# A change to a kernel

A Trainium2 kernel in Tile. Each change is traced through the code before it is run; then its result is given, and at the end why.

## The inputs

From the reference program:

~~~python
D_MODEL = 1024
BATCH = 1
SEQ = 1024
DEPTH = 1
N_MEM = 256
HEAD_DIM = 64
ATTN_WIDTH = D_MODEL // 2
CONV_WIDTH = D_MODEL // 4
XATTN_WIDTH = D_MODEL // 4
N_ATTN_HEADS = ATTN_WIDTH // HEAD_DIM
N_XATTN_HEADS = 4
XATTN_HEAD_DIM = XATTN_WIDTH // N_XATTN_HEADS
MIX_WIDTH = ATTN_WIDTH + CONV_WIDTH + XATTN_WIDTH
IN_PROJ_WIDTH = 3 * ATTN_WIDTH + 3 * CONV_WIDTH + XATTN_WIDTH
DILATED_PATTERNS = ((128, 1), (512, 4), (2048, 16))
CONV_K = 3
D_FF = 4 * D_MODEL
ROPE_THETA = 10000.0
EPS = 1e-6
NEG_INF = -1e30
kernel_name = "hybrid_dilated_attn_shortconv_memxattn_block"
_drawn_inputs = setup_inputs
def setup_inputs(seed: int = 0) -> dict:
    key = jax.random.key(seed)
    ks = jax.random.split(key, 20)
    f32 = jnp.float32
    def w(k, shape, fan_in):
        return jax.random.normal(k, shape, f32) * (fan_in ** -0.5)
    def gain(k, width):
        return 1.0 + 0.05 * jax.random.normal(k, (DEPTH, width), f32)
    x = jax.random.normal(ks[0], (BATCH, SEQ, D_MODEL), f32)
    mem = jax.random.normal(ks[1], (BATCH, N_MEM, D_MODEL), f32)
    offset = jax.random.randint(ks[2], (BATCH, 1), 0, 1024, dtype=jnp.int32)
    positions = offset + jnp.arange(SEQ, dtype=jnp.int32)[None, :]
    return {
        "x": x,
        "mem": mem,
        "positions": positions,
        "g_pre_mix": gain(ks[3], D_MODEL),
        "g_mem": gain(ks[4], D_MODEL),
        "w_in": w(ks[5], (DEPTH, D_MODEL, IN_PROJ_WIDTH), D_MODEL),
        "w_mem_kv": w(ks[6], (DEPTH, D_MODEL, 2 * XATTN_WIDTH), D_MODEL),
        "conv_w": w(ks[7], (DEPTH, CONV_K, CONV_WIDTH), CONV_K),
        "g_attn_out": gain(ks[8], ATTN_WIDTH),
        "g_conv_out": gain(ks[9], CONV_WIDTH),
        "g_xattn_out": gain(ks[10], XATTN_WIDTH),
        "w_out": w(ks[11], (DEPTH, MIX_WIDTH, D_MODEL), MIX_WIDTH),
        "g_post_mix": gain(ks[12], D_MODEL),
        "g_pre_mlp": gain(ks[13], D_MODEL),
        "w_up": w(ks[14], (DEPTH, D_MODEL, D_FF), D_MODEL),
        "w_down": w(ks[15], (DEPTH, D_FF, D_MODEL), D_FF),
        "g_post_mlp": gain(ks[16], D_MODEL),
    }
def setup_inputs(seed=0):
    import zlib
    import numpy as np
    out = dict(_drawn_inputs(seed))
    spreads = {}
    factors = {'g_conv_out': 3.235, 'g_xattn_out': 2.943}
    for name, (base, spread) in spreads.items():
        noise = np.random.default_rng([zlib.crc32(name.encode()), seed]).standard_normal(out[name].shape)
        drawn = base * np.exp(spread * noise) if base else spread * noise
        out[name] = __import__('jax').numpy.asarray(drawn.astype(out[name].dtype))
    for name, factor in factors.items():
        out[name] = (out[name] * factor).astype(out[name].dtype)
    return out
~~~

## The kernel

This version passes the check below. Parts that the changes do not touch are left out, as marked.

~~~python
import math
from contextlib import ExitStack
import numpy as np
import concourse.bass as bass
import concourse.tile as tile
from concourse import mybir
from concourse._compat import with_exitstack
F = mybir.dt.float32
R = mybir.dt.float32r
I = mybir.dt.int32
AF = mybir.ActivationFunctionType
OP = mybir.AluOpType
PE, ACT, DVE, POOL = (getattr(mybir.EngineType, n) for n in ("PE", "Activation", "DVE", "Pool"))
AX = mybir.AxisListType
PSUM = bass.MemoryType.PSUM
DRAM = bass.MemoryType.DRAM
S = 1024
D = 1024
NS = S // 128
KT = D // 128
FF = 4 * D
NM = 256
EPS = 1e-6
BIG = 1e30
TWO_PI = float(np.float32(2.0 * math.pi))
def turns_chunks():
    from fractions import Fraction
    pi = Fraction(31415926535897932384626433832795028841971693993751, 10 ** 49)
    rest = 1 / (2 * pi)
    out = []
    for n in range(5):
        unit = Fraction(1, 2 ** (14 + 12 * n))
        q = rest // unit
        out.append(float(q * unit))
        rest -= q * unit
    return out
@with_exitstack
def hybrid_block(ctx, tc, x, mem, positions, g_pre_mix, g_mem, w_in, w_mem_kv, conv_w, g_attn_out,
# ... lines 39 to 43 left out
    def pool(name, bufs=1, space=None, side="left"):
        kw = {"space": space} if space is not None else {"side": side, "reuse_waits": "tile"}
        return tc.tile_pool(name=name, bufs=bufs, **kw)
# ... lines 47 to 51 left out
    y_d = dram.tile([S, D], F, name="y_d")
    x1_d = dram.tile([S, D], F, name="x1_d")
    def stage(cols=1024, name="stage"):
        return stg.tile([128, cols], F, name=name, tag="stage")
    def bank(tag, bufs, cols=512):
        return ps.tile([128, cols], F, name=tag, tag=tag, bufs=bufs)
    def mm_bank(cols=512):
        return bank("mm", 2, cols)
    def pt_bank():
        return bank("pt", 2)
    def s_bank():
        return bank("sc", 2)
    def ot_bank():
        return bank("ot", 1)
    def tp_bank():
        return bank("tp", 1)
    def copy(o, i, scale=1.0):
        nc.scalar.activation(o, i, AF.Copy, scale=scale)
    def lo_part(lo, src, hi, scale=None):
        if scale is None:
            nc.vector.tensor_sub(lo, src, hi.bitcast(F))
        else:
            nc.vector.scalar_tensor_tensor(lo, src, scale, hi.bitcast(F), op0=OP.mult, op1=OP.subtract)
    def split(hi, lo, src):
        copy(hi, src)
        lo_part(lo, src, hi)
    def mm3(o, a_hi, a_lo, b_hi, b_lo, first, last):
        nc.tensor.matmul(o, a_hi, b_hi, start=first, stop=False)
        nc.tensor.matmul(o, a_hi, b_lo, start=False, stop=False)
        nc.tensor.matmul(o, a_lo, b_hi, start=False, stop=last)
    ident = consts.tile([128, 128], F, name="ident")
    half_neg = consts.tile([128, 1], F, name="half_neg")
    nc.vector.memset(half_neg, -0.5)
    def bcast_load(dst, src_row, n):
        nc.sync.dma_start(dst, bass.AP(tensor=src_row.tensor, offset=src_row.offset, ap=[[0, 128], [1, n]]))
    def gain(src):
        g = gpool.tile([128, 1024], F, name="gain", tag="gain")
        bcast_load(g, src[0], 1024)
        return g
    def rstd(ss, width):
        n = ss.shape[1]
        ms = small.tile([128, n], F, name="ms", tag="ms")
        widths = width if isinstance(width, (list, tuple)) else [width] * n
        i = 0
        while i < n:
            k = i
            while k < n and widths[k] == widths[i]:
                k += 1
            nc.vector.tensor_scalar(ms[:, i:k], ss[:, i:k], 1.0 / widths[i], EPS, op0=OP.mult, op1=OP.add)
            i = k
        r = small.tile([128, n], F, name="rstd", tag="rstd")
        nc.gpsimd.tensor_tensor(r, ms, half_neg.to_broadcast([128, n]), op=OP.pow)
        return r
    def mean_eps(ss, width):
        e = small.tile([128, 1], F, name="mse", tag="mse", bufs=8)
        nc.vector.tensor_scalar(e, ss, 1.0 / width, EPS, op0=OP.mult, op1=OP.add)
        return e
    def rstd2(ss, width, e):
        ms = small.tile([128, 1], F, name="ms", tag="ms")
        nc.vector.tensor_scalar(ms, ss, 1.0 / width, e, op0=OP.mult, op1=OP.add)
        r = small.tile([128, 1], F, name="rstd", tag="rstd")
        nc.gpsimd.tensor_tensor(r, ms, half_neg, op=OP.pow)
        return r
    def sumsq(acc, src, cols):
        sq = junk.tile([128, 1024], mybir.dt.bfloat16, name="sq", tag="sq")
        nc.scalar.activation(sq[:, :cols], src, AF.Square, accum_out=acc)
    def norm_to(o, src, g, r):
        nc.vector.scalar_tensor_tensor(o, src, r, g, op0=OP.mult, op1=OP.mult)
    def transpose_split(src, hi, lo, col, quads=(0, 1), bank=None):
        for q in quads:
            t = (bank or pt_bank)()
            for i in range(4):
                k = 4 * q + i
                nc.tensor.transpose(t[:, i * 128:(i + 1) * 128], src[:, k * 128:(k + 1) * 128], ident)
            v = t.rearrange("p (k s) -> p k s", k=4)
            split(hi[:, 4 * q:4 * q + 4, col:col + 128], lo[:, 4 * q:4 * q + 4, col:col + 128], v)
# ... lines 128 to 131 left out
    hh = ph.tile([128, KT, S], R, name="hh")
    hl = ph.tile([128, KT, S], R, name="hl")
    apool = ExitStack()
    ac = apool.enter_context(pool("aconst", 1))
    kv = apool.enter_context(pool("kv", 1))
    rp = apool.enter_context(pool("rope", 2))
    pp = apool.enter_context(pool("probs", 1))
    order = [7, 6, 5, 4, 3, 2, 1, 0]
    U, L = slice(0, 64), slice(64, 128)
    NSETS, NP, NT = 5, 4, 3
    pos = kv.tile([NS, 128], I, name="pos", tag="QK", bufs=5)
    extra = kv.tile([128, 256], F, name="extra", tag="QK", bufs=5)
    ones, posf = extra[:1, :128], extra[:NS, 128:]
    invf = ac.tile([128, 32], F, name="invf")
    taps = consts.tile([128, 2, 3], F, name="taps")
    first = consts.tile([128, 1], F, name="first")
    nc.scalar.activation(first, half_neg, AF.Square)
    cos = ac.tile([128, NS, 32], F, name="cos")
    sin = ac.tile([128, NS, 32], F, name="sin")
    XT = {}
    tokens = [x[st * 128:(st + 1) * 128] for st in order] + [mem[t * 128:(t + 1) * 128] for t in range(2)]
    def load_x(n):
        XT[n] = stage(name="xt")
        nc.sync.dma_start(XT[n], tokens[n])
    def load_w(src, c0s, width, n_kt, get=None, later=None, engines=None, lows=None, between={}):
        even = len(c0s) == 3 and c0s[2] - c0s[1] == c0s[1] - c0s[0] > 0
        cols = width * len(c0s)
        engines = engines or [nc.gpsimd]
        res = []
        for k0 in range(0, KT, n_kt):
            raw = get() if get else stage(name="wraw")
            rv = raw[:, :n_kt * cols].rearrange("p (k c) -> p k c", k=n_kt)
            if even:
                step = c0s[1] - c0s[0]
                rows = src[k0 * 128:(k0 + n_kt) * 128, :3 * step].rearrange("(k p) (i c) -> p k i c", p=128, i=3)
                for k in range(n_kt):
                    nc.sync.dma_start(rv[:, k].rearrange("p (i c) -> p i c", i=3),
                                      rows[:, k, :, c0s[0]:c0s[0] + width])
                    between.get(k0 + k, lambda: None)()
            for i, c0 in enumerate(c0s if not even else ()):
                nc.sync.dma_start(rv[:, :, i * width:(i + 1) * width],
                                  src[k0 * 128:(k0 + n_kt) * 128, c0:c0 + width].rearrange(
                                      "(k p) c -> p k c", p=128))
            for k in range(n_kt):
                wt = []
                res.append(wt)
                def cut(rv=rv, k=k, wt=wt, eng=engines[(k0 + k) % len(engines)]):
                    wt.append(pw.tile([128, 384], R, name="wh", tag="wh", bufs=8))
                    wt.append(pw.tile([128, 384], R, name="wl", tag="wl", bufs=8))
                    copy(wt[0][:, :cols], rv[:, k])
                    def low():
                        eng.tensor_sub(wt[1][:, :cols], rv[:, k], wt[0][:, :cols].bitcast(F))
                    if lows is None:
                        low()
                    else:
                        lows.append(low)
                if later is None:
                    cut()
                else:
                    later.append(cut)
        return res
    def load_w_in(j, **kw):
        return load_w(w_in, [128 * j, 512 + 128 * j, 1024 + 128 * j], 128, 2, **kw)
    ROUND = 1.5 * 2.0 ** 23
    def tables():
        def part(pool_, name, tag, bufs):
            return pool_.tile([128, NS, 32], F, name=name, tag=tag, bufs=bufs)
        A, A2 = part(pp, "tabA", "YT", 2), part(pp, "tabA2", "YT", 2)
        T, Ff = part(pp, "tabT", "yo", 1), part(pp, "tabF", "tmp", 1)
        A1 = rp.tile([128, NS, 32], R, name="tabA1", tag="ra", bufs=1)
        Ii = rp.tile([128, NS, 32], I, name="tabI", tag="rb", bufs=1)
        pf = ac.tile([128, NS], F, name="pf")
        v = nc.vector
        a1 = A1.bitcast(F)
        c = turns_chunks()
        full = [128, NS, 32]
        yield v.tensor_copy(posf, pos)
        t = s_bank()
        nc.tensor.transpose(t[:, :NS], posf, ident[:NS, :NS])
        yield v.tensor_copy(pf, t[:, :NS])
        yield v.tensor_mul(A, pf[:, :, None].to_broadcast(full), invf[:, None, :].to_broadcast(full))
        yield v.tensor_copy(A1, A)
        yield v.tensor_sub(A2, A, a1)
        yield v.tensor_scalar(T, a1, c[4], None, op0=OP.mult)
        for a, k in ((A2, 3), (a1, 3), (A2, 2)):
            yield v.scalar_tensor_tensor(T, a, c[k], T, op0=OP.mult, op1=OP.add)
        for a, k in ((a1, 2), (A2, 1), (a1, 1), (A2, 0), (a1, 0)):
            yield v.tensor_scalar(Ii, a, c[k], None, op0=OP.mult)
            yield v.scalar_tensor_tensor(Ff, a, c[k], Ii, op0=OP.mult, op1=OP.subtract)
            yield v.tensor_add(T, T, Ff)
        def reduce():
            v = nc.vector
            for o, shift in ((sin, 0.0), (cos, 0.25)):
                if shift:
                    v.tensor_scalar(T, T, shift, None, op0=OP.add)
                v.tensor_scalar(Ff, T, ROUND, ROUND, op0=OP.add, op1=OP.subtract)
                v.tensor_sub(o, T, Ff)
                v.tensor_scalar(o, o, 0.5, -0.5, op0=OP.min, op1=OP.max)
        reduces.append(reduce)
    reduces = []
    mt_h, mt_l = [], []
    def x_sums(n):
        ss = small.tile([128, 1], F, name="ss", tag="ss")
        sumsq(ss, XT[n], 1024)
        RS[n] = rstd(ss, D)
    def x_norm(n):
        norm_to(XT[n], XT[n], g_tok[n // NS], RS[n])
    def x_turn(n, q):
        t = pt_bank()
        for i in range(4):
            k = 4 * q + i
            nc.tensor.transpose(t[:, i * 128:(i + 1) * 128], XT[n][:, k * 128:(k + 1) * 128], ident)
        v = t.rearrange("p (k s) -> p k s", k=4)
        if n < NS:
            cl = slice(order[n] * 128, (order[n] + 1) * 128)
            split(hh[:, 4 * q:4 * q + 4, cl], hl[:, 4 * q:4 * q + 4, cl], v)
        else:
            if n == NS:
                mt_h.append(pp.tile([128, 4, 256], R, name="mth", tag="P", bufs=NP))
                mt_l.append(pp.tile([128, 4, 256], R, name="mtl", tag="P", bufs=NP))
            cl = slice((n - NS) * 128, (n - NS + 1) * 128)
            split(mt_h[q][:, :, cl], mt_l[q][:, :, cl], v)
    RS = {}
    XT[0] = stage(name="xt")
    for q in range(2):
        nc.sync.dma_start(XT[0][:, q * 512:(q + 1) * 512], tokens[0][:, q * 512:(q + 1) * 512])
    row = kv.tile([128, S], F, name="g_row", tag="QK", bufs=NSETS)
    nc.sync.dma_start(row[:1], g_pre_mix)
    nc.vector.memset(ones, 1.0)
    g_tok = {0: ac.tile([128, S], F, name="g_pre", tag="bias")}
    def load_gain(n, dst, src):
        g_tok[n] = dst
        bcast_load(dst, src[0], 1024)
    def small_loads():
        nc.sync.dma_start(pos, positions[0].rearrange("(t p) -> t p", p=128))
        nc.sync.dma_start(invf, bass.AP(tensor=invf_in.tensor, offset=invf_in.offset, ap=[[0, 128], [1, 32]]))
    cuts, lows = [], []
    wj = load_w_in(0, get=lambda: pp.tile([128, 1024], F, name="P", tag="P", bufs=NP), later=cuts, lows=lows,
                   engines=[nc.vector, nc.gpsimd],
                   between={0: lambda: nc.sync.dma_start(ident, ident_in), 4: lambda: load_x(1), 7: small_loads})
    QT, VT = {}, {}
    def rope(p, st, eng=None, where=None):
        eng = eng or nc.vector
        qk = p[:, :256].rearrange("p (a b) -> p a b", b=32)
        wa, wb = where or ((rp, "ra"), (rp, "rb"))
        A, B = (t.tile([128, 8, 32], F, name=tag, tag=tag, bufs=1) for t, tag in (wa, wb))
        eng.tensor_mul(A, qk, cos[:, st, None, :].to_broadcast([128, 8, 32]))
        eng.tensor_mul(B, qk, sin[:, st, None, :].to_broadcast([128, 8, 32]))
        q = rp.tile([128, 2, 128], F, name="qk", tag="qk", bufs=3)
        av = A.rearrange("p (a h) b -> p a h b", h=2)
        bv = B.rearrange("p (a h) b -> p a h b", h=2)
        qv = q.rearrange("p t (a h b) -> p (t a) h b", h=2, b=32)
        eng.tensor_sub(qv[:, :, 0], av[:, :, 0], bv[:, :, 1])
        eng.tensor_add(qv[:, :, 1], av[:, :, 1], bv[:, :, 0])
        return q
    def proj_steps(j, c, w):
        V, q, banks = [], {}, {}
        def mms(i, k0, k1):
            st = 2 * c + i
            if k0 == 0:
                banks[i] = mm_bank()
                if not V:
                    V.append(kv.tile([128, 2, 2, 128], R, name="V", tag="V", bufs=NSETS))
                    VT[j, c] = V[0]
            p = banks[i]
            for k in range(k0, k1):
                a, b = hh[:, k, st * 128:(st + 1) * 128], hl[:, k, st * 128:(st + 1) * 128]
                mm3(p[:, :384], a, b, w[k][0], w[k][1], k == 0, k == KT - 1)
            if k1 == KT:
                q[i] = rope(p, st)
                v = p[:, 256:384].rearrange("p (h e) -> p h e", h=2)
                split(V[0][:, i, :, 0:64], V[0][:, i, :, 64:128], v)
        def turn():
            tp = tp_bank()
            for t in range(2):
                for i in range(2):
                    nc.tensor.transpose(tp[:, t * 256 + i * 128:t * 256 + (i + 1) * 128], q[i][:, t], ident)
            QT[j, c] = qk_parts(tp)
        steps = []
        cost = 2 * 3 * 160
        if c < 0:
            for k0 in range(0, KT, 2):
                for i in (1, 0):
                    steps.append((cost, lambda i=i, k0=k0: mms(i, k0, k0 + 2)))
        else:
            for i in (1, 0):
                for k0 in range(0, KT, 2):
                    steps.append((cost, lambda i=i, k0=k0: mms(i, k0, k0 + 2)))
        return steps, (4 * 107, turn)
    def run(steps):
        for _, f in steps:
            f()
    def with_cuts(steps, cuts):
        cut = [(0, lambda a=a: [f() for f in a]) for a in [cuts[k:k + 2] for k in range(0, KT, 2)]]
        res = cut[:1]
        for n, step in enumerate(steps):
            res += cut[n + 1:n + 2] + [step]
        return res
    def ahead(f, *args):
        with tc.high_priority(10):
            f(*args)
    def weave(main, fill):
        tm, tf = sum(c for c, _ in main), sum(c for c, _ in fill)
        dm = df = 0.0
        n = 0
        for c, f in main:
            while n < len(fill) and df * tm <= dm * tf:
                fill[n][1]()
                df += fill[n][0]
                n += 1
            f()
            dm += c
        run(fill[n:])
    def hi_lo(T, t):
        copy(T[U, 0], t[U])
        copy(T[L, 1], t[L])
        lo_part(T[L, 0], t[U], T[U, 0])
        lo_part(T[U, 1], t[L], T[L, 1])
    def qk_parts(t, copy=copy):
        T = kv.tile([128, 2, 2, 256], R, name="QK", tag="QK", bufs=NSETS)
        hi_lo(T, t.rearrange("p (n c) -> p n c", n=2))
        K = kv.tile([128, 2, 256], R, name="KS", tag="KS", bufs=NSETS)
        copy(K[U], T[L, :, 1].bitcast(F))
        copy(K[L], T[U, :, 1].bitcast(F))
        return T, K
    def scores(o, q, k, ks):
        nc.tensor.matmul(o, q, k, start=True, stop=False)
        nc.tensor.matmul(o, q, ks, start=False, stop=True)
    def pt_parts(t, n):
        th = pp.tile([128, 512], R, name="th", tag="th", bufs=NT)
        tl = pp.tile([128, 512], R, name="tl", tag="tl", bufs=NT)
        split(th[:, :n], tl[:, :n], t[:, :n])
        return th, tl
    def combine(YT, ot, h):
        a, b = (slice(0, 64), slice(64, 128)) if h == 0 else (slice(64, 128), slice(0, 64))
        tmp = pp.tile([128, 256], F, name="tmp", tag="tmp", bufs=1)
        copy(tmp[a], ot[b, h * 256:(h + 1) * 256])
        nc.vector.tensor_add(YT[a], ot[a, h * 256:(h + 1) * 256], tmp[a])
    def y_store(YT, den, c, e0):
        rd = small.tile([128, 4], F, name="rd", tag="rd")
        nc.vector.reciprocal(rd, den)
        tp = tp_bank()
        for i in range(2):
            nc.tensor.transpose(tp[:, i * 128:(i + 1) * 128], YT[:, i * 128:(i + 1) * 128], ident)
        yo = pp.tile([128, 256], F, name="yo", tag="yo", bufs=1)
        nc.vector.tensor_mul(yo.rearrange("p (a b) -> p a b", b=64),
                             tp[:, :256].rearrange("p (a b) -> p a b", b=64),
                             rd[:, :, None].to_broadcast([128, 4, 64]))
        nc.sync.dma_start(y_d[c * 256:(c + 1) * 256, e0:e0 + 128].rearrange("(i p) e -> p i e", p=128),
                          yo.rearrange("p (i e) -> p i e", i=2))
    def head_steps(j, c, h, shared):
        P = [None, None]
        def qk(i):
            qb = 2 * c + i
            nk = (qb + 1) * 128
            if "den" not in shared:
                shared["den"] = small.tile([128, 4], F, name="den", tag="den")
            den = shared["den"]
            p = pp.tile([128, 1024], F, name="P", tag="P", bufs=NP)
# ... lines 391 to 393 left out
            for b0 in range(0, nk, 512):
                s = s_bank()
                n = min(512, nk - b0)
                for k0 in range(0, n, 256):
                    T, K = QT[j, (b0 + k0) // 256]
# ... lines 399 to 401 left out
                m = small.tile([128, 1], F, name="m", tag="m")
                nc.vector.tensor_tensor_reduce(out=p[:, b0:b0 + n], in0=s[:, :n], in1=bias[:, off + b0:off + b0 + n],
                                               op0=OP.add, op1=OP.min, scale=-0.125, scalar=mi, accum_out=m)
            nc.scalar.activation(p[:, :nk], p[:, :nk], AF.Exp, scale=-1.0, bias=m,
                                 accum_out=den[:, 2 * i + h:2 * i + h + 1])
            P[i] = p
        parts = {}
        def turn(kp):
            t = pt_bank()
            blocks = [(0, 0), (0, 1), (1, 0), (1, 1)] if kp < c else [(0, 0), (0, 1), (1, 1)]
            for n, (kb, i) in enumerate(blocks):
                col = (2 * kp + kb) * 128
                nc.tensor.transpose(t[:, n * 128:(n + 1) * 128], P[i][:, col:col + 128], ident)
            parts[kp] = pt_parts(t, 128 * len(blocks))
        def pv(kp):
            if kp == 0 and h == 0:
                shared["ot"] = ot_bank()
                shared["YT"] = pp.tile([128, 256], F, name="YT", tag="YT", bufs=2)
            o = shared["ot"][:, h * 256:(h + 1) * 256]
            V = VT[j, kp]
            for n, b in enumerate(parts[kp]):
                nc.tensor.matmul(o, V[:, 0, h], b[:, 0:256], start=(kp == 0 and n == 0), stop=False,
                                 skip_group_check=True)
            for n, b in enumerate(parts[kp]):
                if kp == c:
                    nc.tensor.matmul(o[:, 128:256], V[:, 1, h], b[:, 256:384], start=False, stop=(n == 1),
                                     skip_group_check=True)
                else:
                    nc.tensor.matmul(o, V[:, 1, h], b[:, 256:512], start=False, stop=False,
                                     skip_group_check=True)
            if kp == c:
                combine(shared["YT"], shared["ot"], h)
        A = [(220 * (c + 1), lambda i=i: ahead(qk, i)) for i in range(2)]
        B = []
        for kp in range(c + 1 + 2):
            if kp <= c:
                B.append((428 if kp < c else 321, lambda kp=kp: turn(kp)))
            if kp >= 2:
                B.append((428, lambda kp=kp: pv(kp - 2)))
        return A, B
    def spread(B, A):
        n = len(B)
        return B[:1] + A[:1] + B[1:(n + 1) // 2] + A[1:] + B[(n + 1) // 2:] if n > 1 else A + B
    RAW, W = {}, {}
    def raw_mms(n, k0):
        st = order[n]
        c, i = divmod(st, 2)
        if k0 == 0:
            W[n] = mm_bank()
            if i:
                VT[0, c] = kv.tile([128, 2, 2, 128], R, name="V", tag="V", bufs=NSETS)
                RAW[c] = pp.tile([128, 2, 256], F, name="qkraw", tag="th" if c % 2 else "tl", bufs=NT)
        p = W[n]
        for k in range(k0, k0 + 2):
            a, b = hh[:, k, st * 128:(st + 1) * 128], hl[:, k, st * 128:(st + 1) * 128]
            mm3(p[:, :384], a, b, wj[k][0], wj[k][1], k == 0, k == KT - 1)
        if k0 + 2 == KT:
            copy(RAW[c][:, i], p[:, :256])
            v = p[:, 256:384].rearrange("p (h e) -> p h e", h=2)
            split(VT[0, c][:, i, :, 0:64], VT[0, c][:, i, :, 64:128], v)
    RQ = {}
    def rope0(n):
        c, i = divmod(order[n], 2)
        if i:
            RQ[c, i] = rope(RAW[c][:, i], order[n])
        else:
            RQ[c, i] = rope(RAW[c][:, i], order[n], nc.gpsimd, ((pp, "yo"), (pp, "tmp")))
    def turn0(c):
        tp = s_bank()
        for t in range(2):
            for i in range(2):
                nc.tensor.transpose(tp[:, t * 256 + i * 128:t * 256 + (i + 1) * 128], RQ[c, i][:, t], ident)
        QT[0, c] = qk_parts(tp)
    def table_steps(n):
        for _ in range(n):
            next(tab, None)
    with tc.manual_schedule(engines={ACT, DVE, POOL, PE}):
        ss = small.tile([128, 2], F, name="ss2", tag="ss2")
        for q in range(2):
            sumsq(ss[:, q:q + 1], XT[0][:, q * 512:(q + 1) * 512], 512)
        s1 = small.tile([128, 1], F, name="s1", tag="s1")
        nc.vector.tensor_add(s1, ss[:, 0:1], ss[:, 1:2])
        r = rstd(s1, D)
        tab = tables()
        for q in range(2):
            cl = slice(q * 512, (q + 1) * 512)
            b = s_bank()
            nc.tensor.matmul(b, ones, row[:1, cl], start=True, stop=True)
            copy(g_tok[0][:, cl], b)
            norm_to(XT[0][:, cl], XT[0][:, cl], g_tok[0][:, cl], r)
        def cut(n=1):
            for _ in range(n):
                cuts.pop(0)()
        def low(n=1):
            for _ in range(n):
                lows.pop(0)()
        cut(2)
        low(2)
        x_turn(0, 0)
        cut()
        low()
        x_turn(0, 1)
        cut()
        low()
        raw_mms(0, 0)
        cut(2)
        low(2)
        raw_mms(0, 2)
        cut()
        x_sums(1)
        low()
        cut()
        low()
        load_x(2)
        load_x(3)
        load_x(4)
        table_steps(3)
        x_norm(1)
        raw_mms(0, 4)
        x_turn(1, 0)
        x_sums(2)
        table_steps(2)
        raw_mms(0, 6)
        x_turn(1, 1)
        x_norm(2)
        x_sums(3)
        for n in range(1, NS):
            if n + 4 < NS + 2:
                load_x(n + 4)
            if n == 4:
                load_gain(1, kv.tile([128, S], F, name="g_mem", tag="QK", bufs=NSETS), g_mem)
            if n == 6:
                cuts = []
                wm = load_w(w_mem_kv, [0], 256, 4, later=cuts, engines=[nc.gpsimd, nc.gpsimd, nc.gpsimd, nc.vector])
            raw_mms(n, 0)
            x_turn(n + 1, 0)
            table_steps(2)
            if n == 5:
                for o in (sin, cos):
                    nc.scalar.activation(o, o, AF.Sin, scale=TWO_PI)
            raw_mms(n, 2)
            x_turn(n + 1, 1)
            if n + 2 < NS + 2:
                x_norm(n + 2)
            if n == 4:
                reduces[0]()
            table_steps(2)
            raw_mms(n, 4)
            if n + 3 < NS + 2:
                x_sums(n + 3)
            table_steps(2)
            for m in {5: (0, 1), 6: (2, 3), 7: (4, 5)}.get(n, ()):
                rope0(m)
            raw_mms(n, 6)
            if n >= 6:
                turn0(9 - n)
        for f in cuts[:2]:
            f()
        bias = ac.tile([128, S], F, name="bias", tag="bias")
        nc.sync.dma_start(bias, bias_in)
        x_turn(NS + 1, 0)
        for f in cuts[2:4]:
            f()
        x_turn(NS + 1, 1)
        rope0(6)
        rope0(7)
        for f in cuts[4:]:
            f()
        turn0(1)
        cuts = []
        wv = load_w(w_mem_kv, [256], 256, 4, later=cuts)
        turn0(0)
    with tc.manual_schedule(engines={ACT, DVE, POOL}):
        KM, VM = [], []
        b = [mm_bank() for _ in range(2)]
        for k in range(KT):
            for pr in range(2):
                c0 = pr * 128
                mm3(b[pr][:, :256], wm[k][0][:, c0:c0 + 128], wm[k][1][:, c0:c0 + 128], mt_h[k // 4][:, k % 4],
                    mt_l[k // 4][:, k % 4], k == 0, k == KT - 1)
            cuts[k]()
        bv = [pt_bank() for _ in range(2)]
        for k in range(KT):
            for t in range(2):
                mm3(bv[t][:, :256], mt_h[k // 4][:, k % 4, t * 128:(t + 1) * 128],
                    mt_l[k // 4][:, k % 4, t * 128:(t + 1) * 128], wv[k][0][:, :256], wv[k][1][:, :256],
                    k == 0, k == KT - 1)
        for pr in range(2):
            T = kv.tile([128, 2, 1, 256], R, name="KM", tag="KM", bufs=2)
            hi_lo(T, b[pr][:, None, :256])
            K = kv.tile([128, 2, 256], R, name="KMS", tag="KMS", bufs=2)
            copy(K[U], T[L, :, 0].bitcast(F))
            copy(K[L], T[U, :, 0].bitcast(F))
            KM.append((T, K))
        for t in range(2):
            vm = kv.tile([128, 4, 128], R, name="VM", tag="VM", bufs=2)
            split(vm[:, :, 0:64], vm[:, :, 64:128], bv[t][:, :256].rearrange("p (h e) -> p h e", h=4))
            VM.append(vm)
    late = []
    def pair_windows(j):
        tasks = [(c, h) for c in (3, 2, 1, 0) for h in range(2)]
        shared = {c: {} for c in range(4)}
        ab = [head_steps(j, c, h, shared[c]) for c, h in tasks]
        out = {c: [] for c in range(4)}
        out[3] += ab[0][0]
        for n, (c, h) in enumerate(tasks):
            nxt = ab[n + 1][0] if n + 1 < len(tasks) else []
            st = spread(ab[n][1], nxt)
            if late:
                st = st[:2] + [late.pop()] + st[2:]
            out[c] += st
            if h == 1:
                late.append((214, lambda c=c: y_store(shared[c]["YT"], shared[c]["den"], c, j * 128)))
        return out
    for j in range(3):
        cuts = []
        wj = load_w_in(j + 1, later=cuts)
        win = pair_windows(j)
        turns = []
        for c in (3, 2, 1, 0):
            steps, turn = proj_steps(j + 1, c, wj)
            if c == 3:
                steps = with_cuts(steps, cuts)
            weave(win[c], steps[:5] + turns + steps[5:])
            turns = [turn]
        run(turns)
    def proj_t(w, c0, half):
        b = mm_bank()
        for k in range(KT):
            mm3(b, w[k][0][:, c0:c0 + 128], w[k][1][:, c0:c0 + 128], hh[:, k, half * 512:(half + 1) * 512],
                hl[:, k, half * 512:(half + 1) * 512], k == 0, k == KT - 1)
        return b
    def proj_t_steps(w, c0, half, done):
        bank_ = []
        def f(k0):
            if k0 == 0:
                bank_.append(mm_bank())
            b = bank_[0]
            for k in range(k0, k0 + 2):
                mm3(b, w[k][0][:, c0:c0 + 128], w[k][1][:, c0:c0 + 128], hh[:, k, half * 512:(half + 1) * 512],
                    hl[:, k, half * 512:(half + 1) * 512], k == 0, k == KT - 1)
            if k0 + 2 == KT:
                done(b)
        return [(6 * 216, lambda k0=k0: f(k0)) for k0 in range(0, KT, 2)]
    QX = {}
    def qx_done(pr, half):
        def f(b):
            T = kv.tile([128, 2, 2, 256], R, name="QK", tag="QK", bufs=NSETS)
            hi_lo(T, b.rearrange("p (n c) -> p n c", n=2))
            for i in range(2):
                QX[2 * half + i, pr] = T[:, :, i]
        return f
    def xattn_steps(c):
        P = [None, None]
        den = {}
        def qk(i):
            if not den:
                for pr in range(2):
                    den[pr] = small.tile([128, 4], F, name=f"den{pr}", tag="den")
            p = pp.tile([128, 1024], F, name="P", tag="P", bufs=NP)
            for pr in range(2):
                s = s_bank()
                T, K = KM[pr]
                for h in range(2):
                    scores(s[:, h * 256:(h + 1) * 256], QX[c, pr][:, h, i * 128:(i + 1) * 128], T[:, h, 0], K[:, h])
                m = small.tile([128, 2], F, name="m2", tag="m2")
                nc.vector.tensor_reduce(m, s.rearrange("p (h k) -> p h k", h=2), axis=AX.X, op=OP.max)
                nc.vector.tensor_scalar(m, m, -0.125, None, op0=OP.mult)
                for h in range(2):
                    cl = slice((2 * pr + h) * 256, (2 * pr + h + 1) * 256)
# ... lines 672 to 675 left out
        def turn(hd):
            t = pt_bank()
            for kb in range(2):
                for i in range(2):
                    n = 2 * kb + i
                    nc.tensor.transpose(t[:, n * 128:(n + 1) * 128],
                                        P[i][:, hd * 256 + kb * 128:hd * 256 + (kb + 1) * 128], ident)
            parts[hd] = pt_parts(t, 512)
        def pv(hd):
            pr, h = divmod(hd, 2)
            if h == 0:
                ot[pr] = ot_bank()
                YT[pr] = pp.tile([128, 256], F, name="YT", tag="YT", bufs=2)
            o = ot[pr][:, h * 256:(h + 1) * 256]
            for kb in range(2):
                for n, b in enumerate(parts[hd]):
                    nc.tensor.matmul(o, VM[kb][:, hd], b[:, kb * 256:(kb + 1) * 256],
                                     start=(kb == 0 and n == 0), stop=(kb == 1 and n == 1))
            combine(YT[pr], ot[pr], h)
        A = [(856, lambda i=i: qk(i)) for i in range(2)]
        B = [(428, lambda: turn(0))]
# ... lines 697 to 705 left out
    def conv_parts(i):
        z, yc = {}, {}
        def c_done(half):
            def f(b):
                if not z:
                    z[0] = stage(name="z")
                copy(z[0][:, half * 512:(half + 1) * 512], b)
            return f
        def start():
            if not yc:
                yc[0] = stage(name="yc")
        def u_done(half):
            def f(b):
                start()
                y, zz = yc[0], z[0]
                s0, s1 = half * 512, (half + 1) * 512
                nc.vector.tensor_mul(zz[:, s0:s1], b, zz[:, s0:s1])
                nc.vector.tensor_scalar(y[:, s0:s1], zz[:, s0:s1], taps[:, i, 2:3], None, op0=OP.mult)
                for d in (1, 2):
                    a = max(s0, d)
                    nc.vector.scalar_tensor_tensor(y[:, a:s1], zz[:, a - d:s1 - d], taps[:, i, 2 - d:3 - d],
                                                   y[:, a:s1], op0=OP.mult, op1=OP.add)
            return f
        def b_done(half):
            def f(b):
                cl = slice(half * 512, (half + 1) * 512)
                nc.vector.tensor_mul(yc[0][:, cl], b, yc[0][:, cl])
            return f
        def turn(half):
            b = tp_bank()
            for n in range(4):
                nc.tensor.transpose(b[:, n * 128:(n + 1) * 128],
                                    yc[0][:, half * 512 + n * 128:half * 512 + (n + 1) * 128], ident)
            o = stage(512, name="yco")
            copy(o, b)
            nc.sync.dma_start(
                y_d[half * 512:(half + 1) * 512, 512 + i * 128:512 + (i + 1) * 128].rearrange(
                    "(t p) e -> p t e", p=128), o.rearrange("p (t e) -> p t e", t=4))
# ... lines 744 to 746 left out
    def both(w, c0, done):
        return proj_t_steps(w, c0, 0, done(0)) + proj_t_steps(w, c0, 1, done(1))
# ... lines 749 to 758 left out
    for n in range(4):
        nxt = xa[n + 1][0] if n < 3 else []
        B = spread(xa[n][1], nxt if n != 1 else [])
        if late:
            B = B[:2] + [late.pop()] + B[2:]
# ... lines 764 to 776 left out
    g_y = gpool.tile([128, 1024], F, name="gy", tag="gain")
# ... lines 778 to 780 left out
    YS, YP, OB, XR = {}, {}, {}, {}
    def xr_load(st):
        XR[st] = stage(name="xr")
        nc.sync.dma_start(XR[st], x[st * 128:(st + 1) * 128])
    def y_norm(st, groups=((0, 512), (512, 256), (768, 256)), get=None):
# ... lines 786 to 793 left out
        ss = small.tile([128, n], F, name="ssy", tag=f"ssy{n}")
# ... lines 795 to 806 left out
    oh = po.tile([128, KT, D], R, name="oh")
    ol = po.tile([128, KT, D], R, name="ol")
    lows = []
    def wo_load(k):
        raw = stage(name="woraw")
        nc.sync.dma_start(raw, w_out[k * 128:(k + 1) * 128])
        copy(oh[:, k], raw)
        lows.append(lambda: lo_part(ol[:, k], raw, oh[:, k]))
    def wo_low():
        if lows:
            lows.pop(0)()
            if WO:
                wo_load(WO.pop(0))
    WO = list(range(KT))
    for _ in range(2):
        wo_load(WO.pop(0))
    g_pm = gx.tile([128, 1024], F, name="g_pm")
    bcast_load(g_pm, g_pre_mlp[0], 1024)
    g_po = gx.tile([128, 1024], F, name="g_po")
    bcast_load(g_po, g_post_mix[0], 1024)
    def y_turn(st, k0, k1):
        if k0 == 0:
            YP[st] = (yt.tile([128, KT, 128], R, name="yh", tag="yh"), yt.tile([128, KT, 128], R, name="yl", tag="yl"))
        y, (yh, yl) = YS[st], YP[st]
        t = pt_bank()
        for k in range(k0, k1):
            nc.tensor.transpose(t[:, (k - k0) * 128:(k - k0 + 1) * 128], y[:, k * 128:(k + 1) * 128], ident)
        split(yh[:, k0:k1], yl[:, k0:k1], t[:, :(k1 - k0) * 128].rearrange("p (k s) -> p k s", s=128))
    YO = {}
    def y_mm(st, part):
        if part == 0:
            YO[st] = [f() for f in ([pt_bank] if st == NS - 1 else [s_bank, mm_bank][st % 2:][:1]) * 2]
        yh, yl = YP[st]
        h, ks = ((0, (0, 1)), (0, (2, 3)), (1, (0, 1)), (1, (2, 3)), (0, (6, 7)), (1, (6, 7)), (0, (4, 5)),
                 (1, (4, 5)))[part]
        for k in ks:
            mm3(YO[st][h], yh[:, k], yl[:, k], oh[:, k, h * 512:(h + 1) * 512], ol[:, k, h * 512:(h + 1) * 512],
                k == 0, k == 5)
# ... lines 845 to 849 left out
        for n, (_, f) in enumerate(tail):
# ... lines 851 to 862 left out
    QB = {(0, 0): "b11", (0, 1): "b21", (1, 0): "b12", (1, 1): "b22"}
    up_pool = ExitStack()
    p2 = up_pool.enter_context(pool("h2T", 1, side="right"))
    TM = {}
    for n in ("b11", "b21", "b22"):
        TM[n] = [p2.tile([128, 4, 512], R, name=n + s, tag=n + s) for s in "hl"]
# ... lines 869 to 872 left out
    RB = {n: (pr4 if n == "b21" else pr).tile([128, 4, 512], F, name="raw_" + n, tag="raw_" + n)
          for n in ("b21", "b11", "b22", "b12")}
    v, g = nc.vector, nc.gpsimd
    def y_tile():
        return yb.tile([128, 1024], F, name="yb", tag="yb")
    def y_post_sums(st):
        o = YO[st]
        ss = small.tile([128, 2], F, name="ss2", tag="ss2")
        ob = OB[st] = stage(name="ob")
        for h in range(2):
            sumsq(ss[:, h:h + 1], o[h], 512)
        v.tensor_mul(ob[:, :512], o[0], g_po[:, :512])
        e = mean_eps(ss[:, 0:1], D)
        yield
        r = rstd2(ss[:, 1:2], D, e)
        v.tensor_mul(ob[:, 512:], o[1], g_po[:, 512:])
        yield r
    def y_post_add(st, r):
        xr, ob = XR[st], OB[st]
        s2 = small.tile([128, 2], F, name="s1b", tag="s1b")
        for h in range(2):
            cl = slice(h * 512, (h + 1) * 512)
            v.scalar_tensor_tensor(xr[:, cl], ob[:, cl], r, xr[:, cl], op0=OP.mult, op1=OP.add)
            sumsq(s2[:, h:h + 1], xr[:, cl], 512)
        nc.sync.dma_start(x1_d[st * 128:(st + 1) * 128], xr)
        return s2
    def y_post_norm(st, s2):
        r = rstd2(s2[:, 1:2], D, mean_eps(s2[:, 0:1], D))
        for h in range(2):
            cl = slice(h * 512, (h + 1) * 512)
            norm_to(OB[st][:, cl], XR[st][:, cl], g_pm[:, cl], r)
    def h2_turn(st, q):
        t = (ot_bank, tp_bank)[q]()
        for i in range(4):
            k = 4 * q + i
            nc.tensor.transpose(t[:, i * 128:(i + 1) * 128], OB[st][:, k * 128:(k + 1) * 128], ident)
        w = t.rearrange("p (k s) -> p k s", k=4)
        n, cl = QB[st // 4, q], slice(st % 4 * 128, st % 4 * 128 + 128)
        copy(RB[n][:, :, cl], w)
        if n in TM:
            split(TM[n][0][:, :, cl], TM[n][1][:, :, cl], w)
    def t_sums(i):
        cl = slice(i * 128, i * 128 + 128)
        b11, b12, b21, b22 = (RB[n][:, :, cl] for n in ("b11", "b12", "b21", "b22"))
        yield v.tensor_sub(b11, b12, b11)
        yield v.tensor_sub(b12, b22, b12)
        yield v.tensor_sub(b22, b22, b11)
        yield v.tensor_sub(b21, b21, b22)
    T_OF = {"t1": "b11", "t2": "b22", "t3": "b12", "t4": "b21"}
    def t_hi(n, c0=0, c1=512):
        copy(TM[n][0][:, :, c0:c1], RB[T_OF[n]][:, :, c0:c1])
    def t_lo(n, c0=0, c1=512):
        lo_part(TM[n][1][:, :, c0:c1], RB[T_OF[n]][:, :, c0:c1], TM[n][0][:, :, c0:c1])
    y_norm(0, ((512, 256),))
    y_norm(1, get=y_tile)
    WR = {}
    def w_raw(ff, get=None):
        raw = get() if get else stage(name="wuraw")
        rv = raw.rearrange("p (k c) -> p k c", k=KT)
        nc.sync.dma_start(rv, w_up[:, ff * 128:(ff + 1) * 128].rearrange("(k p) c -> p k c", p=128))
        WR[ff] = rv
    NPAIR = FF // 256
    AFORMS = {1: "a11", 2: "a12", 3: "s4", 4: "a22", 5: "s1", 6: "s2", 7: "s3"}
    f_d = [{n: dram.tile([1024, 512], F, name=f"f_{n}_{c}") for n in AFORMS.values()} for c in range(2)]
    FORMS = {1: ("a11", "b11"), 2: ("a12", "b21"), 3: ("s4", "b22"), 4: ("a22", "t4"), 5: ("s1", "t1"),
# ... lines 938 to 941 left out
    SX, SY, WO_, PB, EF, AR = {}, {}, {}, {}, {}, {}
    SP = mybir.EngineType.SP
    def w_op(i):
        free = w_high if i < 5 and w_high else w_low
        slot = free.pop(0)
        w = slot[0].tile([128, 2, 4, 128], R, name="wop", tag=slot[1]) if isinstance(slot[1], str) else \
            slot[0][:, slot[1]]
        return (free, slot), w
    def e_tile():
        slot = e_free.pop(0)
        return slot, slot[0].tile([128, 512], F, name="ef", tag=slot[1]) if isinstance(slot[1], str) else \
            slot[0][:, slot[1]]
    def a_block(p, n):
        w = WR[2 * p + (n[1] == "2")]
        return w[:, 0:4] if n[2] == "1" else w[:, 4:8]
    def w_sum(p, i):
        a11, a12, a21, a22 = (a_block(p, n) for n in ("a11", "a12", "a21", "a22"))
        if i == 1:
            SX[p] = ps_.tile([128, 4, 128], F, name="sx", tag=f"sx{p % 2}")
            v.tensor_add(SX[p], a21, a22)
        elif i == 2:
            SY[p] = ps_.tile([128, 4, 128], F, name="sy", tag=f"sy{p % 2}")
            v.tensor_sub(SY[p], SX[p], a11)
        elif i == 3:
            v.tensor_sub(SX[p], a11, a21)
        elif i == 4:
            v.tensor_sub(SY[p], a12, SY[p])
    S_OF = {"s1": SX, "s2": SY, "s3": SX, "s4": SY}
    def w_src(p, i):
        n = FORMS[i][0]
        return S_OF[n][p] if n[0] == "s" else a_block(p, n)
    def w_hi(p, i):
        WO_[p, i] = w_op(i)
        copy(WO_[p, i][1][:, 0], w_src(p, i))
    def w_lo(p, i):
        w = WO_[p, i][1]
        lo_part(w[:, 1], w_src(p, i), w[:, 0])
    def prep(p, i):
        for n in {6: (1, 2), 5: (4,), 7: (3,)}.get(i, ()):
            w_sum(p, n)
        w_hi(p, i)
        w_lo(p, i)
    def f_out(p, n, t):
        c, r = p // 8, p % 8 * 128
        nc.sync.dma_start(f_d[c][n][r:r + 128], t)
    def relu2(t, src=None):
        nc.scalar.activation(t, t if src is None else src, AF.Relu)
        nc.scalar.activation(t, t, AF.Square)
    CHAIN = {6: 1, 7: 1, 4: 1, 3: 5}
    def product(p, i):
# ... lines 992 to 998 left out
        else:
            b = PB[p, i] = (pt_bank if i == 2 else tp_bank if p % 2 else ot_bank)()
        for k in range(4):
            nc.tensor.matmul(b, w[:, 0, k], th[:, k], start=(k == 0 and not prev), stop=False, skip_group_check=True)
            nc.tensor.matmul(b, w[:, 0, k], tl[:, k], start=False, stop=False, skip_group_check=True)
            nc.tensor.matmul(b, w[:, 1, k], th[:, k], start=False, stop=(k == 3), skip_group_check=True)
        slot[0].append(slot[1])
    def product_out(p, i):
# ... lines 1007 to 1024 left out
            def forms():
                e[0] = e_tile()
                a11, a21, a22, s1 = e[1][1], e[6][1], e[5][1], e[0][1]
                v.tensor_add(s1, a21, a22)
                v.tensor_sub(a21, a11, a21)
                v.tensor_sub(a22, s1, a11)
                f_out(p, "s1", s1)
                f_out(p, "s3", a21)
                f_out(p, "s2", a22)
# ... lines 1034 to 1039 left out
            def last():
                v.tensor_sub(e[1][1], t, e[5][1])
                f_out(p, "s4", e[1][1])
                e_free.extend(e[n][0] for n in (0, 6, 5, 4, 1))
# ... lines 1044 to 1073 left out
    ORDER = (1, 5, 6, 3, 7, 2, 4)
    NCH, NSUB = 2, 4
    steps = [(c, i, s) for c in range(NCH) for i in ORDER for s in range(NSUB)]
    a_todo = list(steps)
    def a_load():
        c, i, s = a_todo.pop(0)
        t = AR[c, i, s] = stage(name="fraw").rearrange("p (k s) -> p k s", k=2)
        nc.sync.dma_start(t, f_d[c][AFORMS[i]][s * 256:s * 256 + 256].rearrange("(k p) s -> p k s", p=128))
    def load_next():
        if loads:
            w_raw(loads.pop(0))
        else:
            a_load()
    with tc.manual_schedule(engines={PE, ACT, DVE, POOL, SP}):
# ... lines 1088 to 1104 left out
        for n in ("t2", "t1", "t3"):
            TM[n] = [pt_.tile([128, 4, 512], R, name=n + s, tag=n + s) for s in "hl"]
# ... lines 1107 to 1168 left out
        e2 = gx.tile([128, 2, 512], F, name="ef", tag="g_po")
        e3 = gpool.tile([128, 2, 512], F, name="ef", tag="gain")
        e1 = gx.tile([128, 2, 512], F, name="ef", tag="g_pm")
# ... lines 1172 to 1178 left out
        TM["t4"] = [pt4.tile([128, 4, 512], R, name="t4" + s, tag="t4" + s) for s in "hl"]
# ... lines 1180 to 1182 left out
    OPS, RT = {}, {}
    AT = {1: "b11", 5: "b11", 6: "b11", 3: "b22", 7: "b12", 2: "b21", 4: "b12"}
    SUMS = {5: ("b11", "b12", "b11"), 6: ("b11", "b22", "b11"), 7: ("b12", "b22", "b12")}
    WD = {"b11": (p2, "b11"), "b12": (p2, "b21"), "b22": (p2, "b22")}
    o_free = [(pt_, n + s) for n in ("t2", "t1", "t3") for s in "hl"] + [(yt, None)] * 2
    def b_load(c, n, s):
        if (n, s) not in RT:
            pl, tag = WD[n]
            t = pl.tile([128, 2, 2, 512], F, name="r_" + n, tag=tag + "hl"[s // 2])
            RT[n, s], RT[n, s + 1] = t[:, 0], t[:, 1]
        i, k = int(n[1]), int(n[2])
        r = (c * 8 + 2 * s) * 256
        src = w_down[r:r + 512, (k - 1) * 512:k * 512].rearrange("(k t p) s -> t p k s", t=2, p=128)[i - 1]
        nc.sync.dma_start(RT[n, s], src)
    def op_slot():
        slot = o_free.pop(0)
        if slot[1]:
            t = slot[0].tile([128, 2, 2, 512], R, name="op", tag=slot[1])
            return slot, t[:, 0], t[:, 1]
        return (slot,) + tuple(yt.tile([128, 2, 512], R, name="op", tag=n) for n in ("yh", "yl"))
    def prep2(c, i, s):
        if i in SUMS:
            o, x, y = SUMS[i]
            v.tensor_sub(RT[o, s], RT[x, s], RT[y, s])
        res = []
        for raw in (AR.pop((c, i, s)), RT[AT[i], s]):
            slot, hi, lo = op_slot()
            split(hi, lo, raw)
            res.append((slot, hi, lo))
        OPS[c, i, s] = res
        if i == 2:
            v.tensor_sub(RT["b12", s], RT["b21", s], RT["b11", s])
# ... lines 1215 to 1217 left out
    with tc.manual_schedule(engines={PE, ACT, DVE, SP}):
        for n, x in enumerate(seq):
            if n == 3:
                t_hi("t4")
                t_lo("t4")
                w4 = pr4.tile([128, 2, 2, 4, 128], R, name="wop", tag="raw_b21")
# ... lines 1224 to 1255 left out
    C = {q: pa.tile([128, 4, 512], F, name=f"c{q}", tag=f"c{q}") for q in (11, 22, 12)}
    C[21] = pr4.tile([128, 4, 512], F, name="c21", tag="raw_b21")
    g_po2 = gain(g_post_mlp)
    BANKS = {}
    def set_banks(c, i):
        fs = [(pt_bank, pt_bank, ot_bank, tp_bank), (mm_bank, mm_bank, s_bank, s_bank)][(i in (5, 3, 2)) != (c % 2)]
        BANKS[c, i] = [f() for f in fs]
    def sub_mm(c, i, s, sts):
        (_, ah, al), (_, bh, bl) = OPS[c, i, s]
# ... lines 1265 to 1270 left out
        for st in sts:
            b = BANKS[c, CHAIN.get(i, i)][st]
            cl = slice(st * 128, st * 128 + 128)
            for k in range(2):
                for m, (x, y) in enumerate(((ah, bh), (ah, bl), (al, bh))):
                    nc.tensor.matmul(b, x[:, k, cl], y[:, k], start=(fresh and s == 0 and k == 0 and m == 0),
                                     stop=(s == NSUB - 1 and k == 1 and m == 2), skip_group_check=True)
    XL, SS, SE = {}, {}, {}
    def x_load(t, get=stage, **kw):
        XL[t] = get(name="x1r") if get is stage else get([128, 1024], F, name="x1r", **kw)
        nc.sync.dma_start(XL[t], x1_d[t * 128:(t + 1) * 128])
    def piece(t, h, src, to):
        if t not in SS:
            SS[t] = small.tile([128, 2], F, name="ssl", tag=f"ssl{t}", bufs=1)
        sumsq(SS[t][:, h:h + 1], src, 512)
        if h:
            SE[t] = mean_eps(SS[t][:, 1:2], D)
        r = None if h else rstd2(SS[t][:, 0:1], D, SE.pop(t))
        v.tensor_mul(to, src, g_po2[:, h * 512:(h + 1) * 512])
        return r
    def finish(t, srcs, r):
        for h in range(2):
            cl = slice(h * 512, (h + 1) * 512)
            v.scalar_tensor_tensor(XL[t][:, cl], srcs[h], r, XL[t][:, cl], op0=OP.mult, op1=OP.add)
            nc.sync.dma_start(out[t * 128:(t + 1) * 128, cl], XL[t][:, cl])
    QUAD = {1: 11, 2: 11, 6: 12, 3: 12, 5: 22, 7: 22, 4: 21}
# ... lines 1297 to 1312 left out
    NEXT = {7: ("b22",), 2: ("b11", "b21"), 4: ("b12",)}
# ... lines 1314 to 1353 left out
_INS = ["x", "mem", "positions", "g_pre_mix", "g_mem", "w_in", "w_mem_kv", "conv_w", "g_attn_out", "g_conv_out",
        "g_xattn_out", "w_out", "g_post_mix", "g_pre_mlp", "w_up", "w_down", "g_post_mlp"]
def constants():
    ident = np.eye(128, dtype=np.float32)
    p = np.arange(128)[:, None]
    delta = p - np.arange(S)[None, :] + 7 * 128
    c = ((delta >= 0) & (delta <= 128)).astype(np.int64)
    c += (delta >= 0) & (delta <= 512) & (delta % 4 == 0)
    c += (delta >= 0) & (delta % 16 == 0)
    bias = np.where(c > 0, 8.0 * np.log(np.maximum(c, 1).astype(np.float64)), -BIG).astype(np.float32)
    invf = (10000.0 ** -(np.arange(32, dtype=np.float64) * 2.0 / 64.0)).astype(np.float32)
    return {"ident": ident, "bias": bias, "invf": invf}
def kernel(**inputs):
# ... lines 1367 to 1371 left out
    args = [nc.dram_tensor(f"in_{n}", a.shape, mybir.dt.from_np(a.dtype), kind="ExternalInput").ap()
            for n, a in arrays.items()]
    o = nc.dram_tensor("out_0", (1, S, D), F, kind="ExternalOutput").ap()
# ... lines 1375 to 1379 left out
~~~

## The check

Each version is built for the chip and then run in the instruction-level simulator with its race detector on. The run must end, and the outputs must be finite and agree with the reference within bounds. A version can fail by a data race, a semaphore race, a deadlock, NaN or inf, wrong values, a read of memory that it has not written, or a refusal by the build. The simulator fills memory that was never written with NaN and refuses most reads of bytes that still belong to an earlier tile. Tile gives a tile its slot at its first write; tiles of one tag take their slots in the order in which the code first writes them, while other ready work may be reordered; a deadlock over slots is found when the kernel is built. The race detector takes semaphore waits and drains, with what follows from them, as order. Queue order serves between TensorE's matmuls and transposes, except in the row-tile case below; on another engine it does not order a compute instruction's write after an earlier compute instruction's read, whatever the distance. It also counts as data races, when nothing orders them, two engines on one PSUM bank and 32-partition quadrant, reads included; two matmuls from different row tiles of one tiling mode into one bank and quadrant; and two Pool instructions in which different Q7 cores both read or both write the same 16 partitions, the cores being counted from each operand's start partition. A wait on an engine's compute instruction covers its earlier compute instructions. Most reads of SBUF or PSUM bytes last written under another tensor's name are refused, padding included.

## Change 1, to the kernel above

~~~diff
--- before.py
+++ after.py
@@ -252,6 +252,14 @@
             cl = slice((n - NS) * 128, (n - NS + 1) * 128)
             split(mt_h[q][:, :, cl], mt_l[q][:, :, cl], v)
     RS = {}
+    zero = kv.tile([128, 384], F, name="zero", tag="V", bufs=NSETS)
+    zr = kv.tile([128, 384], R, name="zr", tag="V", bufs=NSETS)
+    nc.vector.memset(zero, 0.0)
+    nc.vector.tensor_copy(zr, zero)
+    def keep(src, n):
+        b = ot_bank()
+        for _ in range(n):
+            nc.tensor.matmul(b[:, :384], src[:, :128], src[:, :384], start=True, stop=True)
     XT[0] = stage(name="xt")
     for q in range(2):
         nc.sync.dma_start(XT[0][:, q * 512:(q + 1) * 512], tokens[0][:, q * 512:(q + 1) * 512])
@@ -483,6 +491,7 @@
         nc.vector.tensor_add(s1, ss[:, 0:1], ss[:, 1:2])
         r = rstd(s1, D)
         tab = tables()
+        keep(zr, 8)
         for q in range(2):
             cl = slice(q * 512, (q + 1) * 512)
             b = s_bank()
@@ -534,6 +543,8 @@
                 cuts = []
                 wm = load_w(w_mem_kv, [0], 256, 4, later=cuts, engines=[nc.gpsimd, nc.gpsimd, nc.gpsimd, nc.vector])
             raw_mms(n, 0)
+            if n == 1:
+                keep(hh[:, 0, 512:], 9)
             x_turn(n + 1, 0)
             table_steps(2)
             if n == 5:
@@ -559,6 +570,7 @@
             f()
         bias = ac.tile([128, S], F, name="bias", tag="bias")
         nc.sync.dma_start(bias, bias_in)
+        keep(hh[:, 0], 9)
         x_turn(NS + 1, 0)
         for f in cuts[2:4]:
             f()
@@ -568,6 +580,7 @@
         for f in cuts[4:]:
             f()
         turn0(1)
+        keep(hh[:, 0], 13)
         cuts = []
         wv = load_w(w_mem_kv, [256], 256, 4, later=cuts)
         turn0(0)
~~~

### Trace

1. The diff, hunk by hunk.
 - Hunk 1: new tiles `zero` (F, [128,384]) and `zr` (R, [128,384]) in pool `kv`, tag `V`, bufs 5; a DVE memset and a DVE copy; helper `keep(src, n)`, which takes one `ot` bank and issues n matmuls `src[:, :128]` by `src[:, :384]` into `b[:, :384]`.
 - Hunk 2: `keep(zr, 8)` after `tab = tables()`, before the gain broadcast matmuls.
 - Hunk 3: at n == 1, after `raw_mms(1, 0)` and before `x_turn(2, 0)`, `keep(hh[:, 0, 512:], 9)`.
 - Hunk 4: after the loop, after the `bias` load, `keep(hh[:, 0], 9)`.
 - Hunk 5: after `turn0(1)`, `keep(hh[:, 0], 13)`.

2. Tag `V` slots and space. A real V tile is [128,2,2,128], which is 512 words or 2048 bytes per partition. The new tiles are 384 words, 1536 bytes. The slot takes the largest tile of the tag, so the pool does not grow. Are the five slots enough? `zero` and `zr` are first written before every V tile, so they take two. In `raw_mms`, `if i:` allocates V at order values 7, 5, 3, 1, that is n = 0, 2, 4, 6. The first three take the free slots. The fourth, at n = 6, needs one back. `zero` has its last read in `nc.vector.tensor_copy(zr, zero)` and `zr` in the 8 matmuls of hunk 2, both far earlier in the fixed order. No cycle arises there, since the release waits only on earlier work.

3. `zero` and `zr` contents. The memset writes all 384 columns of `zero`; the copy reads all 384 and writes all 384 of `zr` as float32r. `keep(zr, 8)` reads columns 0 to 127 and 0 to 383, all written. The DVE read after write is Tile's to guard, as is the PE read after the DVE write. The operands are SBUF, both R, with K = 128, M = 128, N = 384. The Trainium skill's PSUM page limits a matmul output to one bank of 512 fp32 columns; 384 fits. This hunk closes.

4. The `ot` bank. `ot_bank` is `bank("ot", 1)`, one buffer. In the printed code real `ot` tiles come in `pv`, after this whole phase, and later. Each `keep` takes a fresh tile of the tag; its predecessor has only PE writes, so release waits on earlier PE instructions and does not block a later one for ever. Could the repeated `start=True, stop=True` into the same columns race? All are TensorE instructions with 128 rows, so they occupy one full tile and queue order serves. No reader of `b` exists, so the result has no consumer and cannot shift an output value. When `pv` later opens the bank, its first matmul for h = 0 has `start=(kp == 0 and n == 0)`, which overwrites, so stale contents are not added.

5. Hunk 3, columns read. `hh[:, 0, 512:]` is [128, 512], covering token columns 512 to 1023 of k = 0. `src[:, :128]` is therefore columns 512 to 639, and `src[:, :384]` is columns 512 to 895. Which of these are written at that point? The only printed writer of `hh` is `x_turn` with `cl = slice(order[n] * 128, (order[n] + 1) * 128)`, and `order = [7, 6, 5, 4, 3, 2, 1, 0]`.
 - `x_turn(0, 0)` writes columns 896 to 1023, k = 0 to 3.
 - `x_turn(1, 0)`, before the loop, writes columns 768 to 895.
 - `x_turn(2, 0)` writes columns 640 to 767; in the loop at n = 1 it is `x_turn(n + 1, 0)`, which stands after the new `keep`.
 - `x_turn(3, 0)` writes columns 512 to 639, at n = 2.

6. Could the scheduler move the writers forward? The block is `with tc.manual_schedule(engines={ACT, DVE, POOL, PE})`, so these engines keep the written order. The dependency Tile records for the later `split` into columns 640 to 767 is a write after the `keep` read, which makes the write wait for the matmuls rather than the other way round. So the nine matmuls read columns 512 to 767 before any write.

7. Could those bytes have been filled under the name `hh` earlier? `hh = ph.tile([128, KT, S], R, name="hh")` is printed, and between it and the loop the only accesses are the `x_turn` writes and `raw_mms` reads. The `raw_mms(0, ...)` and `raw_mms(1, ...)` reads take columns of blocks 7 and 6 only. Lines 128 to 131, left out of the print, stand before the tile is made. Nothing printed fills blocks 5 and 4. The stationary operand is wholly unwritten (block 4) and of the moving operand the first 256 columns are unwritten (blocks 4 and 5). The read is of never-written SBUF, on the first of the nine matmuls.

8. Does the absence of a consumer excuse it? The output `b` is dropped, so outputs stay finite. The check, however, counts a read of memory the kernel has not written as a failure by itself, and the simulator has NaN in those bytes. The matmul would also produce NaN in all 384 columns of PSUM, since its whole stationary operand is NaN; the unwritten read is the earlier event.

9. Hunks 4 and 5. After the loop, `x_turn(7, ...)` (at n = 6) has written block 0, `x_turn(6, ...)` block 1 and `x_turn(5, ...)` block 2. `keep(hh[:, 0])` reads columns 0 to 127 and 0 to 383, that is blocks 0 to 2, all written. Both are sound. `hh` is not written after that in the printed lines of this phase, so no later write collides.

10. Weighing. Slots, space, banks and operands close. The one fault is the read at n == 1 of `hh` blocks 4 and 5, certain on every schedule because the order is fixed. The forecast is a stop at that first matmul for reading unwritten memory; a report worded as NaN on the way is the alternative.

Verdict before the run: it reads memory that it has not written, or goes out of bounds (chance of passing: 4 in 100).

### Result

The version read memory that it had not written, or went out of bounds.

~~~text
RuntimeError: Attempt to read data for sbuf tensor hh_83 (id: 8) accessed memory that's uninitialized
~~~

## Trying a fix

Step 5 found it: the message's `hh_83` is tile `hh`, whose columns 512 to 767 are unwritten when `keep(hh[:, 0, 512:], 9)` runs. Only 256 columns are ready against the 384 read; `zr` supplies all 384 and keeps the nine matmuls in place.

~~~diff
--- before.py
+++ after.py
@@ -545,5 +545,5 @@
             raw_mms(n, 0)
             if n == 1:
-                keep(hh[:, 0, 512:], 9)
+                keep(zr, 9)
             x_turn(n + 1, 0)
             table_steps(2)
~~~

`zr` is fully written before the block and no V tile has taken its slot at n == 1. Its life grows, but the V tiles at n = 0, 2 and 4 find three free slots, and the one at n = 6 can take the slot of `zero`, or that of `zr` after its last read. The later reads of `hh[:, 0]` need blocks 0 to 2, all written. The remaining risk is a refusal or race hidden behind the first stop. Chance of passing: 92 in 100.

The patched version passed the check.

The run confirms that the refused read is gone and that the whole patched version passes; it was not run on a chip. The patch cures the fault and keeps nine matmuls at the same place, but on zeros instead of `hh` data, with `zr` held longer. "Only 256 columns are ready" counts all of 768 to 1023; of the 384 columns read, 128 were ready. Placing the original call after `x_turn(3, 0)` at n = 2 would also put the read after all its writes; that version was not run.

## Why change 1 failed

The deciding rule is the check's: SBUF that the kernel has not written may as a rule not be read by a plain matmul, whether or not the result is used. Before the change, `raw_mms(n, ...)` took only block `order[n]`, which `x_turn(n, ...)` had already filled.

A chip would likely not be harmed: nothing reads `b`, and by the PSUM page of the Trainium skill a `start=True` matmul overwrites, so the garbage stays out of the outputs. That is not run on a chip.

The trace in hindsight. The forecast was right. Step 5 decided it, by setting the columns read against `order`; steps 6 and 7 ruled out an earlier write.

Step 10 left NaN on the way as an alternative; the message settles it as the refused read. The patched version differs in that one line, so the slot, bank and operand doubts closed in steps 2, 3, 4 and 9 hold in the simulator, with `zr` now in use until n = 1.

To carry over. When a filler matmul is added to keep TensorE busy, check that every column of its operands is written before that point in the fixed order, especially where a buffer is filled from its high blocks downward, even if the result is never read.
